# Double-buffering the activation rows of the up projection: two alternating seven-row sets, a shared two-row scratch and per-set store semaphores

A Trainium2 kernel in raw Bass, reviewed for correctness before it was run.

## The reference

~~~python
import math
import jax, jax.numpy as jnp
from jax import lax
import numpy as np
D_MODEL = 1024
BATCH = 1
SEQ = 1024
DEPTH = 1
CHUNK = 64
D_MIX = D_MODEL
POOL_WIDTH = D_MIX // 2
POOL_WINDOWS = (2, 4, 8, 16)
POOL_GROUPS = len(POOL_WINDOWS)
POOL_CH = POOL_WIDTH // POOL_GROUPS
HEAD_DIM = 64
N_Q_HEADS = (D_MIX - POOL_WIDTH) // HEAD_DIM
N_KV_HEADS = 2
Q_PER_KV = N_Q_HEADS // N_KV_HEADS
WINDOW = 128
N_WIN_CHUNKS = WINDOW // CHUNK
D_FF = 4 * D_MODEL
Q_WIDTH = N_Q_HEADS * HEAD_DIM
KV_WIDTH = N_KV_HEADS * HEAD_DIM
IN_WIDTH = POOL_WIDTH + Q_WIDTH + 2 * KV_WIDTH
NORM_EPS = 1e-6
MASK_VALUE = -1e30
kernel_name = "hybrid_pool_swa_sink_alibi_trunk"
def rms_norm(x, g):
    xf = x.astype(jnp.float32)
    y = xf * lax.rsqrt(jnp.mean(xf * xf, axis=-1, keepdims=True) + NORM_EPS)
    return (y * g.astype(jnp.float32)).astype(x.dtype)
def alibi_slopes(n_heads):
    return jnp.asarray([2.0 ** (-8.0 * (h + 1) / n_heads) for h in range(n_heads)], dtype=jnp.float32)
def pool_mixer(u, pool_w, pool_scale):
    B, S, _ = u.shape
    ug = u.reshape(B, S, POOL_GROUPS, POOL_CH).astype(jnp.float32)
    cs = jnp.pad(jnp.cumsum(ug, axis=1), ((0, 0), (1, 0), (0, 0), (0, 0)))
    t = jnp.arange(S)
    outs = []
    for g, w in enumerate(POOL_WINDOWS):
        csg = cs[:, :, g]
        lo = jnp.maximum(t + 1 - w, 0)
        win_sum = csg[:, t + 1] - csg[:, lo]
        count = jnp.minimum(t + 1, w).astype(jnp.float32)[None, :, None]
        outs.append(win_sum / count - ug[:, :, g])
    pooled = jnp.stack(outs, axis=2).astype(u.dtype)
    mixed = jnp.einsum('bsgc,gcd->bsgd', pooled, pool_w)
    return mixed.reshape(B, S, POOL_WIDTH) * pool_scale
def swa_sink_attention(q, k, v, q_norm_g, k_norm_g, sinks):
    B, S = q.shape[:2]
    NC = S // CHUNK
    q = rms_norm(q, q_norm_g)
    k = rms_norm(k, k_norm_g)
    qc = q.reshape(B, NC, CHUNK, N_KV_HEADS, Q_PER_KV, HEAD_DIM)
    kc = k.reshape(B, NC, CHUNK, N_KV_HEADS, HEAD_DIM)
    vc = v.reshape(B, NC, CHUNK, N_KV_HEADS, HEAD_DIM)
    def band(xc):
        shifted = []
        for r in range(N_WIN_CHUNKS - 1, -1, -1):
            shifted.append(jnp.pad(xc, ((0, 0), (r, 0), (0, 0), (0, 0), (0, 0)))[:, :NC])
        return jnp.concatenate(shifted, axis=2)
    kb, vb = band(kc), band(vc)
    KL = N_WIN_CHUNKS * CHUNK
    s = jnp.einsum('bnikgd,bnjkd->bnkgij', qc, kb,
                   preferred_element_type=jnp.float32) * (1.0 / math.sqrt(HEAD_DIM))
    i_pos = jnp.arange(CHUNK)[:, None] + (N_WIN_CHUNKS - 1) * CHUNK
    j_pos = jnp.arange(KL)[None, :]
    dist = jnp.abs(i_pos - j_pos).astype(jnp.float32)
    slopes = alibi_slopes(N_Q_HEADS).reshape(N_KV_HEADS, Q_PER_KV)
    s = s - slopes[:, :, None, None] * dist
    key_chunk = jnp.arange(NC)[:, None] - (N_WIN_CHUNKS - 1) + jnp.arange(KL)[None, :] // CHUNK
    valid = key_chunk >= 0
    s = jnp.where(valid[None, :, None, None, None, :], s, MASK_VALUE)
    sink = sinks.astype(jnp.float32).reshape(N_KV_HEADS, Q_PER_KV)[None, None, :, :, None, None]
    m = jnp.maximum(jnp.max(s, axis=-1, keepdims=True), sink)
    p = jnp.exp(s - m)
    p = p / (jnp.sum(p, axis=-1, keepdims=True) + jnp.exp(sink - m))
    o = jnp.einsum('bnkgij,bnjkd->bnikgd', p.astype(vb.dtype), vb)
    return o.reshape(B, S, Q_WIDTH)
def setup_inputs(seed: int = 0) -> dict:
    key = jax.random.key(seed)
    ks = jax.random.split(key, 12)
    f32 = jnp.float32
    x = jax.random.normal(ks[0], (BATCH, SEQ, D_MODEL), f32)
    norm1_g = 1.0 + 0.05 * jax.random.normal(ks[1], (DEPTH, D_MODEL), f32)
    w_in = jax.random.normal(ks[2], (DEPTH, D_MODEL, IN_WIDTH), f32) * D_MODEL ** -0.5
    pool_w = jax.random.normal(ks[3], (DEPTH, POOL_GROUPS, POOL_CH, POOL_CH), f32) * POOL_CH ** -0.5
    pool_scale = 1.0 + 0.1 * jax.random.normal(ks[4], (DEPTH, POOL_WIDTH), f32)
    q_norm_g = 1.0 + 0.05 * jax.random.normal(ks[5], (DEPTH, HEAD_DIM), f32)
    k_norm_g = 1.0 + 0.05 * jax.random.normal(ks[6], (DEPTH, HEAD_DIM), f32)
    sinks = 0.5 * jax.random.normal(ks[7], (DEPTH, N_Q_HEADS), f32)
    w_out = jax.random.normal(ks[8], (DEPTH, D_MIX, D_MODEL), f32) * D_MIX ** -0.5
    norm2_g = 1.0 + 0.05 * jax.random.normal(ks[9], (DEPTH, D_MODEL), f32)
    w_up = jax.random.normal(ks[10], (DEPTH, D_MODEL, D_FF), f32) * D_MODEL ** -0.5
    w_down = jax.random.normal(ks[11], (DEPTH, D_FF, D_MODEL), f32) * D_FF ** -0.5
    return {"x": x, "norm1_g": norm1_g, "w_in": w_in, "pool_w": pool_w,
            "pool_scale": pool_scale, "q_norm_g": q_norm_g, "k_norm_g": k_norm_g,
            "sinks": sinks, "w_out": w_out, "norm2_g": norm2_g,
            "w_up": w_up, "w_down": w_down}
def reference(x, norm1_g, w_in, pool_w, pool_scale, q_norm_g, k_norm_g, sinks,
              w_out, norm2_g, w_up, w_down):
    B, S, _ = x.shape
    for l in range(DEPTH):
        h = rms_norm(x, norm1_g[l])
        proj = jnp.einsum('bsd,de->bse', h, w_in[l])
        u = proj[..., :POOL_WIDTH]
        q = proj[..., POOL_WIDTH:POOL_WIDTH + Q_WIDTH].reshape(B, S, N_Q_HEADS, HEAD_DIM)
        k = proj[..., POOL_WIDTH + Q_WIDTH:POOL_WIDTH + Q_WIDTH + KV_WIDTH].reshape(B, S, N_KV_HEADS, HEAD_DIM)
        v = proj[..., POOL_WIDTH + Q_WIDTH + KV_WIDTH:].reshape(B, S, N_KV_HEADS, HEAD_DIM)
        a = pool_mixer(u, pool_w[l], pool_scale[l])
        b = swa_sink_attention(q, k, v, q_norm_g[l], k_norm_g[l], sinks[l])
        x = x + jnp.einsum('bse,ed->bsd', jnp.concatenate([a, b], axis=-1), w_out[l])
        h2 = rms_norm(x, norm2_g[l])
        hid = jnp.square(jax.nn.relu(jnp.einsum('bsd,df->bsf', h2, w_up[l])))
        x = x + jnp.einsum('bsf,fd->bsd', hid, w_down[l])
    return x
_drawn_inputs = setup_inputs
def setup_inputs(seed=0):
    import zlib
    import numpy as np
    out = dict(_drawn_inputs(seed))
    spreads = {}
    factors = {'q_norm_g': 7.525, 'k_norm_g': 7.373, 'sinks': 8.0}
    for name, (base, spread) in spreads.items():
        noise = np.random.default_rng([zlib.crc32(name.encode()), seed]).standard_normal(out[name].shape)
        drawn = base * np.exp(spread * noise) if base else spread * noise
        out[name] = __import__('jax').numpy.asarray(drawn.astype(out[name].dtype))
    for name, factor in factors.items():
        out[name] = (out[name] * factor).astype(out[name].dtype)
    return out
~~~

## The kernel before

This version passed the check below.

Parts that the change does not touch are left out, as marked.

~~~python
import concourse.bass as bass
from concourse import mybir
from contextlib import ExitStack
F32 = mybir.dt.float32
F32R = mybir.dt.float32r
BF16 = mybir.dt.bfloat16
ALU = mybir.AluOpType
ACT = mybir.ActivationFunctionType
AX = mybir.AxisListType
P = 128
BANK = 512
HI, LO = 0, 1
def hybrid_trunk(nc, x, x_T, columns, w_in, pool_w, w_out, norm2_g, w_up, w_down, out):
    SEQ, D = x.shape[1], x.shape[2]
    IN_W = w_in.shape[2]
    GROUPS = pool_w.shape[1]
    POOL_W = GROUPS * P
    HD = 64
    NQ = (IN_W - POOL_W - 2 * P) // HD
    D_FF = w_up.shape[2]
    CHUNK = HD
    Q_W = NQ * HD
    KT = D // P
    NT = SEQ // P
    NCH = 2 * NT
    PAIRS = NQ // 2
    WINDOWS = [2 << g for g in range(GROUPS)]
    HALO = WINDOWS[-1]
    EPS = 1e-6
    MASK = -1e30
    NF = D_FF // P
    NCK = NF // 2
    HALF = SEQ // 2
    KH = KT // 2
    ORDER = [h * KH + m for m in range(KH) for h in range(2)]
# ... lines 36 to 42 left out
    x1_keep = nc.dram_tensor("x1_keep", [NT, P, D], F32, kind="Internal").ap()
    h_keep = nc.dram_tensor("h_keep", [7, NCK, P, HALF], F32, kind="Internal").ap()
    with ExitStack() as ctx:
        def sem(name):
            return ctx.enter_context(nc.semaphore(name))
        base = nc.sbuf_base + -nc.sbuf_base % 64
        def place(name, kb, shape, dtype):
            t = nc.alloc_sbuf_tensor_at(name, shape, dtype, offset=base + kb * 1024)
            return t[tuple(slice(None) for _ in shape)]
        X_AT = {(0, 1): 0, (0, 0): 16, (1, 0): 32, (1, 1): 48}
        xs = {q: place(f"xs{q[0]}{q[1]}", kb, [P, 2, KH, HALF], F32R) for q, kb in X_AT.items()}
        def act(part, kh, t, parts=slice(0, P)):
            return xs[kh, t // KH][parts, part, :, (t % KH) * P:(t % KH + 1) * P]
        def act_f(part, kh, t, parts=slice(0, P)):
            return act(part, kh, t, parts).bitcast(F32)
        WGT = 2 * KT * IN_W
        wgt = place("wgt", 64, [P, WGT], F32R)
        w_in_s = wgt[:, :].rearrange("p (k h e) -> p k h e", k=KT, h=2)
        w_out_s = wgt[:, 0:2 * KT * D].rearrange("p (k h n) -> p k h n", k=KT, h=2)
        FREE = 16320
        mem = place("mem", 144, [P, FREE], F32)
        at = [0]
        def take(words):
            a = at[0]
            at[0] += words
            assert at[0] <= FREE
            return a
        def view(a, words):
            return mem[:, a:a + words]
        KV_W = 2 * P
        UB = HALO + P
# ... lines 74 to 103 left out
        W_OUT_SLOT = [0, 1, 2, 3, 4, 0, 1, 4]
# ... lines 105 to 115 left out
        NH = NQ + 2
        minus_half = small(NH)
        edge = small(GROUPS * HALO).rearrange("p (g j) -> p g j", g=GROUPS)
        ssq, var, rinv = small(2 * NT), small(2 * NT), small(2 * NT)
        h_ssq, h_var, h_rinv = small(NH), small(NH), small(NH)
        pair = lambda: [small(PAIRS) for _ in range(2)]
        smax, neg_max, sink_gap, sink_exp, row_sum, denom, inv_den = (pair() for _ in range(7))
        t_op = {m: place(f"t_{m}", kb, [P, 2, KH, HALF], F32R) for m, kb in (("M6", 64), ("M4", 80), ("M5", 96))}
        t_pair = place("t_pair", 144, [P, KH, 4, KH, P], F32)
        ring = [place(f"ring{i}", kb, [P, 2, KH, P], F32R) for i, kb in enumerate((128, 132, 112, 116, 120, 124))]
        raw = [place(f"raw{i}", kb, [P, KT, 2 * P], F32) for i, kb in enumerate((176, 136))]
        w_diff = [place(f"w_diff{i}", 184 + 2 * i, [P, KH, P], F32) for i in range(2)]
        u_one, u_seven, u_two = ([place(f"{n}{i}", kb + 2 * i, [P, HALF], F32) for i in range(2)]
                                 for n, kb in (("u_one", 188), ("u_seven", 192), ("u_two", 196)))
        h_buf = place("h_buf", 144, [P, 9, HALF], F32)
        d_raw = {"B11": place("d_raw11", 64, [P, NCK, BANK], F32), "B12": place("d_raw12", 32, [P, NCK, BANK], F32),
                 "B22": place("d_raw22", 96, [P, NCK, BANK], F32)}
        d_raw["B21"] = d_raw["B12"]
        s_in = [place(f"s_in{i}", kb, [P, 2, HALF], F32) for i, kb in enumerate((200, 176, 180))]
        s_op = [place(f"s_op{i}", kb, [P, 2, 2, HALF], F32R) for i, kb in enumerate((16, 0, 136))]
        b_op = [place(f"b_op{i}", kb, [P, 2, 2, BANK], F32R) for i, kb in enumerate((24, 8, 128))]
        b_sum = [place(f"b_sum{i}", kb, [P, 2, BANK], F32) for i, kb in enumerate((184, 188))]
        bank = [ctx.enter_context(nc.psum_tensor(f"bank{i}", [P, BANK], F32)) for i in range(8)]
        KV_B, Q_B, U_B = 2, 3, 4
        XT_B = [[5, 6], [1, 7]]
        UT_B, QT_B, KT_B = 0, 1, 7
        MIX_B, SC_B, OUT_B = 0, [5, 6], 7
        TOK_B = [2, 3, 4, 0]
        cols_in, pool_map_in, x_tok_in = sem("cols_in"), sem("pool_map_in"), sem("x_tok_in")
        xT_in = [sem(f"xT_in{i}") for i in range(2)]
        resid_in = [sem(f"resid_in{i}") for i in range(NT)]
        norm2_in = sem("norm2_in")
        w_in_in = [sem(f"w_in_in{i}") for i in range(6)]
        w_out_in = [sem(f"w_out_in{i}") for i in range(5)]
        stored = sem("stored")
        x1_kept = [sem(f"x1_kept{m}") for m in range(KH)]
        raw_in = [sem(f"raw_in{i}") for i in range(2)]
        h_first_kept, h_rest_kept = sem("h_first_kept"), sem("h_rest_kept")
        d_in = {q: [sem(f"d_in_{q}_{i}") for i in range(8)] for q in ("B11", "B12", "B22", "B21")}
        s_in_landed = [sem(f"s_in_landed{i}") for i in range(3)]
        x1_back = [sem(f"x1_back{i}") for i in range(2)]
        zeroed, setup_pool, setup_dve, setup_done = sem("zeroed"), sem("setup_pool"), sem("setup_dve"), sem("setup_done")
        pads_ready = sem("pads_ready")
        sumsq_ready, var_ready, rinv_ready, x_norm_ready = sem("sumsq_ready"), sem("var_ready"), sem("rinv_ready"), sem("x_norm_ready")
        xT_done, xT_hi, xT_lo = sem("xT_done"), sem("xT_hi"), sem("xT_lo")
        w_in_hi, w_in_lo = sem("w_in_hi"), sem("w_in_lo")
        rows_hi, rows_lo = sem("rows_hi"), sem("rows_lo")
        in_done = sem("in_done")
        kv_done, q_done = sem("kv_done"), sem("q_done")
        kv_copied, q_copied, u_copied = sem("kv_copied"), sem("q_copied"), sem("u_copied")
# ... lines 166 to 182 left out
        b12_kept, t_step, t_hi, t_lo = sem("b12_kept"), sem("t_step"), sem("t_hi"), sem("t_lo")
        up_done, act_read, dve_read = sem("up_done"), sem("act_read"), sem("dve_read")
        relu_done, h_ready, h_sum = sem("relu_done"), sem("h_ready"), sem("h_sum")
        op_hi, op_lo, b_summed = sem("op_hi"), sem("op_lo"), sem("b_summed")
        dn_group, dn_done, dn_evac = sem("dn_group"), sem("dn_done"), sem("dn_evac")
        KV_COLS, Q_COLS, U_COLS = slice(POOL_W + Q_W, IN_W), slice(POOL_W, POOL_W + Q_W), slice(0, POOL_W)
        PIECES = {0: (KV_COLS, Q_COLS, U_COLS), 1: (slice(POOL_W, IN_W), U_COLS)}
        def w_pieces(k):
            return PIECES.get(k, (slice(0, IN_W),))
        def w_count(k, cols=U_COLS):
            done = sum(len(w_pieces(j)) for j in range(k))
            return done + 1 + min(i for i, c in enumerate(w_pieces(k)) if c.start <= cols.start and cols.stop <= c.stop)
        NTOK = 2 * NT
        FIRST_XT = [(0, 0), (0, 1), (1, 0), (1, 1)]
        UP = ("M1", "M7", "M6", "M4", "M5", "M2", "M3")
        X_OP = {"M1": xs[0, 0], "M2": xs[1, 0], "M3": xs[1, 1], "M7": xs[0, 1], **t_op}
        SEQ = ([(c, m) for c in range(2) for m in ("M1", "M2")] + [(c, "M7") for c in range(2)]
               + [(0, "M6"), (0, "M4"), (0, "M5"), (1, "M6"), (0, "M3"), (1, "M4"), (1, "M5"), (2, "M1"), (1, "M3")]
               + [(c, m) for c in range(2, NCK) for m in UP if (c, m) != (2, "M1")])
        N_UP = len(SEQ)
        PQR = ((3, 5, 2), (0, 6, 4))
        A22, E, A11, C, DD, SA, SB, A12, A21 = range(9)
        def done_at(c, m):
            return SEQ.index((c, m)) + 1
        def act_at(c, m):
            return sum(1 for d in SEQ[:done_at(c, m)] if d[1] in ("M1", "M7", "M6", "M3"))
        def xt_bank(T, i):
            return bank[XT_B[T % 2][i]]
        def xT_count(T, i):
            return FIRST_XT.index((T, i)) + 1 if T < 2 else 2 * T + i + 1
        def weight_block(n):
            c, m = SEQ[n]
            r = raw[c % 2]
            return {"M1": r[:, 0:KH, 0:P], "M6": r[:, 0:KH, 0:P], "M2": r[:, KH:KT, 0:P], "M3": r[:, KH:KT, 0:P],
                    "M5": r[:, 0:KH, P:2 * P], "M4": r[:, KH:KT, P:2 * P], "M7": w_diff[c % 2]}[m]
        DOWN = ((SA, "B11", None, None, ((1, 0, ALU.add), (1, 1, ALU.subtract))),
# ... lines 219 to 224 left out
        SUMMED = [p for p in range(7) if DOWN[p][2]]
        NG = NCK // 2
        DOWN_BANK = ((3, 5, 2, 1), (0, 6, 4, 7))
        def group_rows(q, g):
            return d_raw[q][:, 2 * g:2 * g + 2, :]
        def tile(t):
            return slice(t * P, (t + 1) * P)
        block = ctx.enter_context(nc.Block())
        @block.sync
        def _(sp):
# ... lines 235 to 246 left out
            def load_w_out(k):
# ... lines 248 to 251 left out
                if k < KT // 2:
                    sp.dma_start(dst, w_out_k[k]).then_inc(done, 16)
                else:
                    for s in range(2):
                        r = POOL_W + (s * PAIRS + k - KT // 2) * HD
                        sp.dma_start(dst[s * HD:(s + 1) * HD, :], w_out[0, r:r + HD, :]).then_inc(done, 16)
            def load_raw(c):
                sp.dma_start(raw[c % 2], w_up_k[:, :, c * 2 * P:(c + 1) * 2 * P]).then_inc(raw_in[c % 2], 16)
            def keep_x1(t):
                sp.wait_ge(tok_added, 2 * t + 2)
                sp.dma_start(x1_keep[ORDER[t]], resid[t]).then_inc(x1_kept[t // 2], 16)
            def keep_h(c):
                sp.wait_ge(h_sum, 5 * c + 3)
                sp.dma_start(h_keep[0:5, c].rearrange("i p n -> p i n"), h_buf[:, 0:5, :]).then_inc(h_first_kept, 16)
                sp.wait_ge(h_sum, 5 * c + 5)
                sp.dma_start(h_keep[5:7, c].rearrange("i p n -> p i n"), h_buf[:, 5:7, :]).then_inc(h_rest_kept, 16)
            def load_s(G):
                p, g = divmod(G, NG)
                if p == 0:
                    sp.wait_ge(h_rest_kept, 16 * (2 * g + 2))
                elif G == NG:
                    sp.wait_ge(h_first_kept, 16 * NCK)
                if G in (1, 2):
                    sp.wait_ge(w_lo, done_at(NCK - 2, "M3"))
                elif G >= 3:
                    sp.wait_ge(op_lo, 2 * (G - 3) + 1)
                sp.dma_start(s_in[G % 3], h_keep[DOWN[p][0], 2 * g:2 * g + 2].rearrange("j p n -> p j n")).then_inc(
                    s_in_landed[G % 3], 16)
            def load_d(q, g):
                i, k = int(q[1]) - 1, int(q[2]) - 1
                js = slice(2 * g, 2 * g + 2)
                sp.dma_start(d_raw[q][:, js, :], w_down_i[i][:, js, k * BANK:(k + 1) * BANK]).then_inc(d_in[q][g], 16)
            def bring_x1(t):
                sp.dma_start(resid[t], x1_keep[t]).then_inc(x1_back[t // KH], 16)
# ... lines 286 to 331 left out
            for t in range(NT):
                keep_x1(t)
            for c in range(NCK):
                if c == NCK - 1:
                    for G in range(3):
                        load_s(G)
# ... lines 338 to 345 left out
                    for g in range(5, 8):
                        load_d("B11", g)
                if c + 2 < NCK:
                    sp.wait_ge(w_lo, done_at(c, "M3"))
                    load_raw(c + 2)
                keep_h(c)
            sp.wait_ge(up_done, N_UP)
            sp.wait_ge(dve_read, 3 * NCK)
            for G in range(5, 7 * NG):
                load_s(G)
                if G == 5:
                    for g in range(3):
                        load_d("B12", g)
                if 6 <= G < 11:
                    load_d("B12", G - 3)
                if G == 5:
                    sp.wait_ge(h_rest_kept, 16 * NCK)
                    sp.wait_ge(h_first_kept, 16 * NCK)
                    for m in range(KH):
                        sp.wait_ge(x1_kept[m], 32)
                if 5 <= G < 9:
                    bring_x1(KH + G - 5)
                if 10 <= G < 18:
                    load_d("B22", G - 10)
                if 15 <= G < 19:
                    bring_x1(G - 15)
                if 26 <= G < 34:
                    sp.wait_ge(b_summed, 2 * NG)
                    load_d("B21", G - 26)
                if G == 4 * NG + 6:
# ... lines 376 to 388 left out
        def _(pool):
            nc.gpsimd.memset(ident, 0.0).then_inc(setup_pool, 1)
            nc.gpsimd.memset(minus_half, -0.5).then_inc(setup_pool, 1)
            pool.wait_ge(setup_pool, 2)
            nc.gpsimd.affine_select(out=ident, in_=ident, compare_op=ALU.not_equal, fill=1.0, base=0,
                                    pattern=[[-1, P]], channel_multiplier=1).then_inc(setup_pool, 1)
            for s in range(2):
                pool.wait_ge(setup_pool, 3 + s)
                nc.gpsimd.iota(dist[s * HD:(s + 1) * HD, :], [[-1, P]], base=CHUNK, channel_multiplier=1,
                               allow_small_or_imprecise_dtypes=True).then_inc(setup_pool, 1)
            pool.wait_ge(setup_pool, 5)
            nc.gpsimd.iota(edge, [[0, GROUPS], [1, HALO]], base=1, channel_multiplier=0,
                           allow_small_or_imprecise_dtypes=True).then_inc(setup_pool, 1)
            pool.wait_ge(setup_pool, 6)
            def inverse_rms(T):
                pool.wait_ge(sumsq_ready, T + 1)
                nc.gpsimd.tensor_scalar(out=var[:, T:T + 1], in0=ssq[:, T:T + 1], scalar1=1.0 / D, scalar2=EPS,
                                        op0=ALU.mult, op1=ALU.add).then_inc(var_ready, 1)
                pool.wait_ge(var_ready, T + 1)
                nc.gpsimd.tensor_tensor(out=rinv[:, T:T + 1], in0=var[:, T:T + 1], in1=minus_half[:, 0:1],
                                        op=ALU.pow).then_inc(rinv_ready, 1)
            def window_sums(t):
                pool.wait_ge(u_T_ready, t + 1)
                if t == 0:
                    pool.wait_ge(pads_ready, 2)
                if t >= 1:
                    pool.wait_ge(mix_done, t)
                sums = [(win_a, 0, u_T, 0, 0, 1), (win_b, 0, win_a, 1, 1, 2),
                        (win_a, 2, win_b, 1, 2, 4), (win_b, 2, win_a, 3, 3, 8)]
                for n, (dst, d0, src, s0, g0, shift) in enumerate(sums):
                    cnt, lo = GROUPS - g0, 2 * shift - 1
                    if n:
                        pool.wait_ge(win_step, 4 * t + n)
                    nc.gpsimd.tensor_tensor(out=dst[:, d0:d0 + cnt, lo:UB], in0=src[:, s0:s0 + cnt, lo:UB],
                                            in1=src[:, s0:s0 + cnt, lo - shift:UB - shift],
                                            op=ALU.add).then_inc(win_step, 1)
            def head_squares(t):
                pool.wait_ge(q_copied, t + 1)
                pool.wait_ge(kv_copied, t + 1)
                qk = qkv[:, 0:Q_W + P]
                nc.gpsimd.tensor_tensor(out=squares, in0=qk, in1=qk, op=ALU.mult).then_inc(squares_ready, 1)
            def head_inverse_rms(t):
                pool.wait_ge(h_ssq_ready, t + 1)
                nc.gpsimd.tensor_scalar(out=h_var, in0=h_ssq, scalar1=1.0 / HD, scalar2=EPS,
                                        op0=ALU.mult, op1=ALU.add).then_inc(h_var_ready, 1)
                pool.wait_ge(h_var_ready, t + 1)
                nc.gpsimd.tensor_tensor(out=h_rinv, in0=h_var, in1=minus_half, op=ALU.pow).then_inc(h_rinv_ready, 1)
            def weight_sums(c, first=True, last=True):
                r = raw[c % 2]
                w11, w12, w21, w22 = (r[:, k:k + KH, f:f + P] for f in (0, P) for k in (0, KH))
                if first:
                    pool.wait_ge(raw_in[c % 2], 16 * (c // 2 + 1))
                    if c >= 2:
                        pool.wait_ge(w_lo, done_at(c - 2, "M7"))
                    nc.gpsimd.tensor_tensor(out=w_diff[c % 2], in0=w11, in1=w21, op=ALU.subtract).then_inc(w_diff_ready, 1)
                    pool.wait_ge(w_diff_ready, c + 1)
                    nc.gpsimd.tensor_tensor(out=w21, in0=w21, in1=w22, op=ALU.add).then_inc(w_one_ready, 1)
                if last:
                    pool.wait_ge(w_one_ready, c + 1)
                    pool.wait_ge(w_lo, done_at(c, "M1"))
                    nc.gpsimd.tensor_tensor(out=w11, in0=w21, in1=w11, op=ALU.subtract).then_inc(w_two_ready, 1)
                    pool.wait_ge(w_two_ready, c + 1)
                    pool.wait_ge(w_lo, done_at(c, "M2"))
                    nc.gpsimd.tensor_tensor(out=w12, in0=w12, in1=w11, op=ALU.subtract).then_inc(w_four_ready, 1)
            inverse_rms(0)
            for t in range(NT + 2):
# ... lines 455 to 458 left out
                if t < NT:
                    head_squares(t)
                    head_inverse_rms(t)
                    if t == 0:
                        inverse_rms(1)
                else:
                    inverse_rms(t)
            for T in range(NT + 2, 2 * NT):
                inverse_rms(T)
                if T == 2 * NT - 3:
                    weight_sums(0, last=False)
                if T == 2 * NT - 2:
                    weight_sums(0, first=False)
                    weight_sums(1, last=False)
            weight_sums(1, first=False)
            def down_sum(G):
                p, g = divmod(G, NG)
                _, qa, qb, op, _ = DOWN[p]
                pool.wait_ge(d_in[qa][g], 16)
                pool.wait_ge(d_in[qb][g], 16)
                if G == SUMMED[0] * NG:
                    pool.wait_ge(h_first_kept, 16 * NCK)
                pool.wait_ge(op_lo, 2 * (G - 1))
                nc.gpsimd.tensor_tensor(out=b_sum[G % 2], in0=group_rows(qa, g), in1=group_rows(qb, g),
                                        op=op).then_inc(b_summed, 1)
            for c in range(2, NCK):
                weight_sums(c)
            for p in SUMMED:
                for g in range(NG):
                    down_sum(p * NG + g)
        @block.scalar
        def _(sc):
            def sum_squares(T, src):
                if T >= 1:
                    sc.wait_ge(sumsq_ready, T)
                nc.scalar.activation(junk, src, ACT.Square, accum_out=ssq[:, T:T + 1]).then_inc(sumsq_ready, 1)
            def sum_squares_x(t):
                sc.wait_ge(x_tok_in, 16 * (t + 1))
# ... lines 497 to 504 left out
            def xT_high(T):
                t = ORDER[T - NT]
                paired = T % 2 == 1
                if paired:
                    sc.wait_ge(x1_kept[(T - NT) // 2], 32)
                    sc.wait_ge(xT_done, 2 * (T - NT) + 1)
                    nc.scalar.activation(t_pair[:, (T - NT) // 2, 0],
                                         xt_bank(T, 0)[:, :].rearrange("p (k n) -> p k n", k=4),
                                         ACT.Copy).then_inc(b12_kept, 1)
                for i in ((1,) if paired else range(2)):
                    sc.wait_ge(xT_done, 2 * (T - NT) + i + 1)
                    src = xt_bank(T, i)[:, :].rearrange("p (k n) -> p k n", k=4)
                    nc.scalar.activation(act(HI, i, t), src, ACT.Copy).then_inc(xT_hi, 1)
                if paired:
                    m = (T - NT) // 2
# ... lines 520 to 531 left out
            def w_out_count(k):
                return sum(16 if j < KT // 2 else 32 for j in range(k + 1) if W_OUT_SLOT[j] == W_OUT_SLOT[k])
            def copy_kv(t):
                if t >= 1:
# ... lines 536 to 581 left out
            def attention_high(t):
                sc.wait_ge(pv_done, t + 1)
                src = bank[OUT_B][:, :].rearrange("p (c t i) -> p t c i", c=2, t=PAIRS)
                nc.scalar.activation(act(HI, 1, t).rearrange("p t (c i) -> p t c i", c=2), src, ACT.Copy).then_inc(att_hi, 1)
            def exponentials(t, kv_heads=(0, 1)):
                for s in kv_heads:
# ... lines 588 to 595 left out
            def split_w(n):
# ... lines 597 to 600 left out
                    sc.wait_ge({"M7": w_diff_ready, "M5": w_one_ready, "M6": w_two_ready, "M3": w_four_ready}[m], c + 1)
                if n < 2:
                    sc.wait_ge(in_done, KT * NT)
                elif n < 6:
                    sc.wait_ge(tok_done, 2 * NT)
                else:
                    sc.wait_ge(up_done, n - 5)
                nc.scalar.activation(ring[n % 6][:, HI], weight_block(n), ACT.Copy).then_inc(w_hi, 1)
            def split_t(m):
                sc.wait_ge(t_step, 4 * KH)
                src = t_pair[:, :, ("M5", "M6", "M4").index(m)].rearrange("p m k n -> p k m n")
                nc.scalar.activation(t_op[m][:, HI].rearrange("p k (m n) -> p k m n", n=P), src, ACT.Copy).then_inc(t_hi, 1)
            def square(h):
                nc.scalar.activation(h_buf[:, h, :], h_buf[:, h, :], ACT.Square).then_inc(h_ready, 1)
            def keep_part(c, m):
                src, dst, freed = {"M1": (PQR[c % 2][0], u_one, 3), "M7": (PQR[c % 2][1], u_seven, 2),
                                   "M6": (PQR[c % 2][0], u_two, 1)}[m]
                sc.wait_ge(up_done, done_at(c, m))
                if c >= 2:
                    sc.wait_ge(dve_read, 3 * (c - 2) + freed)
                if m == "M1" and c == 0:
                    sc.wait_ge(rows_lo, KT)
                if m == "M6" and c == 0:
                    sc.wait_ge(xT_done, 2 * NT)
                nc.scalar.activation(dst[c % 2], bank[src][:, :], ACT.Copy).then_inc(act_read, 1)
            def added_z(c, i):
                h = (A12, A22, A11)[i]
                sc.wait_ge(dve_read, 3 * c + i + 1)
                nc.scalar.activation(h_buf[:, h, :], h_buf[:, h, :], ACT.Relu).then_inc(relu_done, 1)
                sc.wait_ge(relu_done, 3 * c + i + 1)
                square(h)
            def chained_z(c):
                sc.wait_ge(up_done, done_at(c, "M3"))
                sc.wait_ge(h_sum, 5 * c)
                nc.scalar.activation(h_buf[:, A21, :], bank[PQR[c % 2][0]][:, :], ACT.Relu).then_inc(act_read, 1)
                sc.wait_ge(act_read, act_at(c, "M3"))
                square(A21)
            def split_operands(G):
                p, g = divmod(G, NG)
                if G < 3:
                    sc.wait_ge(up_done, done_at(NCK - 1, ("M1", "M7", "M5")[G]))
                    if G == 2:
                        sc.wait_ge(w_lo, N_UP)
                elif (G - 2) % NG == 0:
                    sc.wait_ge(dn_done, 4 * ((G - 2) // NG))
                else:
                    sc.wait_ge(dn_group, (G - 3) // NG * (NG - 1) + (G - 3) % NG + 1)
                sc.wait_ge(s_in_landed[G % 3], 16 * (G // 3 + 1))
                nc.scalar.activation(s_op[G % 3][:, HI], s_in[G % 3], ACT.Copy).then_inc(op_hi, 1)
                if p in SUMMED:
                    sc.wait_ge(b_summed, SUMMED.index(p) * NG + g + 1)
                    src = b_sum[G % 2]
                else:
                    sc.wait_ge(d_in[DOWN[p][1]][g], 16)
                    src = group_rows(DOWN[p][1], g)
                nc.scalar.activation(b_op[G % 3][:, HI], src, ACT.Copy).then_inc(op_hi, 1)
            sc.dma_start(cols, columns).then_inc(cols_in, 16)
            x_high(0, (0,))
# ... lines 659 to 742 left out
        def _(dve):
# ... lines 744 to 748 left out
            def xT_low(T):
                t = ORDER[T - NT]
                paired = T % 2 == 1
                for i in ((1,) if paired else range(2)):
                    dve.wait_ge(xT_hi, 2 * T + (1 if paired else i + 1))
                    src = xt_bank(T, i)[:, :].rearrange("p (k n) -> p k n", k=4)
                    nc.vector.tensor_tensor(out=act(LO, i, t), in0=src, in1=act_f(HI, i, t),
# ... lines 756 to 760 left out
            def x_combine(m):
                T = NT + 2 * m + 1
# ... lines 763 to 775 left out
            def normed_x1(t):
                T = NT + t
# ... lines 778 to 795 left out
            def pooled(t):
# ... lines 797 to 803 left out
                for g in range(GROUPS):
                    nc.vector.scalar_tensor_tensor(out=sums[g][:, HALO:UB], in0=sums[g][:, HALO:UB],
                                                   scalar=1.0 / WINDOWS[g], in1=u_T[:, g, HALO:UB],
                                                   op0=ALU.mult, op1=ALU.subtract).then_inc(
                                                       pooled_ready if g == GROUPS - 1 else pool_step, 1)
            def place_values(t):
                dve.wait_ge(kv_copied, t + 1)
# ... lines 811 to 822 left out
            def softmax_head(t, kv_heads=(0, 1)):
                for s in kv_heads:
                    n = 2 * t + s
                    dve.wait_ge(scores_done, n + 1)
                    src = bank[SC_B[s]][:, :].rearrange("p (c t j) -> p c t j", c=2, t=2)
                    dst = scores[s].rearrange("p (c t) j -> p c t j", c=2)
                    slopes = bias[:, 2 * s:2 * s + 2, :]
                    if t == 0:
                        nc.vector.tensor_tensor(out=dst[:, 0, :, CHUNK:], in0=src[:, 0, :, CHUNK:], in1=slopes[:, :, CHUNK:],
                                                op=ALU.add)
                        nc.vector.tensor_tensor(out=dst[:, 1, :, :], in0=src[:, 1, :, :], in1=slopes,
                                                op=ALU.add).then_inc(biased, 1)
                    else:
                        both = slopes.rearrange("p (c t) j -> p c t j", c=1).to_broadcast([P, 2, 2, P])
                        nc.vector.tensor_tensor(out=dst, in0=src, in1=both, op=ALU.add).then_inc(biased, 1)
                    dve.wait_ge(biased, n + 1)
                    nc.vector.reduce_max(smax[s], scores[s], axis=AX.X).then_inc(max_ready, 1)
# ... lines 840 to 864 left out
            def attention_low(t):
                dve.wait_ge(att_hi, t + 1)
                src = bank[OUT_B][:, :].rearrange("p (c t i) -> p t c i", c=2, t=PAIRS)
                hi, lo = (part.rearrange("p t (c i) -> p t c i", c=2) for part in (act_f(HI, 1, t), act(LO, 1, t)))
                nc.vector.tensor_tensor(out=lo, in0=src, in1=hi, op=ALU.subtract).then_inc(att_lo, 1)
            def add_out(G, bank_of_out, t, dh):
                dve.wait_ge(tok_done, G + 1)
# ... lines 872 to 881 left out
            def t_low(m):
                dve.wait_ge(t_hi, ("M6", "M4", "M5").index(m) + 1)
                src = t_pair[:, :, ("M5", "M6", "M4").index(m)].rearrange("p m k n -> p k m n")
                hi, lo = (t_op[m][:, part].rearrange("p k (m n) -> p k m n", n=P) for part in (HI, LO))
                nc.vector.tensor_tensor(out=lo, in0=src, in1=hi.bitcast(F32), op=ALU.subtract).then_inc(t_lo, 1)
            def add_z(c, i):
                src, kept, h = ((PQR[c % 2][1], u_two, A12), (PQR[c % 2][0], u_seven, A22),
                                (PQR[c % 2][2], u_one, A11))[i]
                dve.wait_ge(up_done, done_at(c, ("M4", "M5", "M2")[i]))
                dve.wait_ge(act_read, act_at(c, ("M6", "M7", "M1")[i]))
                if i == 0:
                    dve.wait_ge(h_sum, 5 * c)
                    if c == 0:
                        dve.wait_ge(t_lo, 3)
                elif i == 1:
                    dve.wait_ge(h_first_kept, 16 * c)
                nc.vector.tensor_tensor(out=h_buf[:, h, :], in0=bank[src][:, :], in1=kept[c % 2],
                                        op=ALU.add).then_inc(dve_read, 1)
            def h_add(c, out, a, b, op, squares_at):
                dve.wait_ge(h_ready, 4 * c + squares_at)
                if out in (E, C, DD):
                    if c:
                        dve.wait_ge(h_first_kept, 16 * c)
                elif c:
                    dve.wait_ge(h_rest_kept, 16 * c)
                nc.vector.tensor_tensor(out=h_buf[:, out, :], in0=h_buf[:, a, :], in1=h_buf[:, b, :],
                                        op=op).then_inc(h_sum, 1)
            def operands_low(G):
                p, g = divmod(G, NG)
                dve.wait_ge(op_hi, 2 * G + 1)
                nc.vector.tensor_tensor(out=s_op[G % 3][:, LO], in0=s_in[G % 3], in1=s_op[G % 3][:, HI].bitcast(F32),
                                        op=ALU.subtract).then_inc(op_lo, 1)
                src = b_sum[G % 2] if p in SUMMED else group_rows(DOWN[p][1], g)
                dve.wait_ge(op_hi, 2 * G + 2)
                nc.vector.tensor_tensor(out=b_op[G % 3][:, LO], in0=src, in1=b_op[G % 3][:, HI].bitcast(F32),
                                        op=ALU.subtract).then_inc(op_lo, 1)
            def add_product(p, st):
                dve.wait_ge(dn_done, 4 * p + st + 1)
                outs = DOWN[p][4]
                for n, (i, k, op) in enumerate(outs):
                    dst = resid[KH * i + st][:, k * BANK:(k + 1) * BANK]
                    ins = nc.vector.tensor_tensor(out=dst, in0=dst, in1=bank[DOWN_BANK[p % 2][st]][:, :], op=op)
# ... lines 924 to 938 left out
            def window_edges():
                for g, w in enumerate(WINDOWS):
                    step(nc.vector.tensor_scalar(out=edge[:, g, :], in0=edge[:, g, :], scalar1=float(w), scalar2=None,
                                                 op0=ALU.min))
                step(nc.vector.reciprocal(edge, edge))
                for g, w in enumerate(WINDOWS):
                    step(nc.vector.tensor_scalar(out=edge[:, g, :], in0=edge[:, g, :], scalar1=float(w), scalar2=None,
                                                 op0=ALU.mult))
# ... lines 947 to 1062 left out
            for G in range(2, 7 * NG):
                operands_low(G)
                p, g = divmod(G - 2, NG)
                if p >= 1 and g < 4:
                    if p in (1, 3) and g == 0:
                        dve.wait_ge(x1_back[1 if p == 1 else 0], 16 * KH)
                    add_product(p - 1, g)
            for st in range(4):
                add_product(6, st)
        @block.tensor
        def _(pe):
# ... lines 1074 to 1235 left out
            def up(n):
# ... lines 1237 to 1247 left out
                if c == 0:
                    pe.wait_ge(xT_lo, 4 * NT - 2 if m in ("M1", "M2") else 4 * NT)
                    if m in t_op:
                        pe.wait_ge(t_lo, ("M6", "M4", "M5").index(m) + 1)
                if m == "M1" and c >= 2:
                    pe.wait_ge(act_read, act_at(c - 2, "M3"))
                elif m == "M7" and c >= 2:
                    pe.wait_ge(dve_read, 3 * (c - 2) + 1)
# ... lines 1256 to 1259 left out
                elif m in ("M6", "M4", "M5"):
                    pe.wait_ge(act_read, act_at(c, {"M6": "M1", "M4": "M7", "M5": "M6"}[m]))
                pe.wait_ge(w_lo, n + 1)
                for k in range(KH):
# ... lines 1264 to 1267 left out
            def down(p, g):
                G = p * NG + g
# ... lines 1270 to 1273 left out
                for j, st in tiles:
                    if g == 0 and j == 0 and p >= 2:
                        pe.wait_ge(dn_evac, 4 * (p - 2) + st + 1)
                    if G in (0, NG) and j == 0 and st == 0:
                        pe.wait_ge(dve_read, 3 * (NCK if G else NCK - 1))
                        pe.wait_ge(act_read, 4 * (NCK if G else NCK - 1))
                    last = passes(bank[DOWN_BANK[p % 2][st]][:, :],
                                  [s_op[G % 3][:, part, j, st * P:(st + 1) * P] for part in (HI, LO)],
# ... lines 1282 to 1294 left out
_INS = ["x", "x_T", "columns", "w_in", "pool_w", "w_out", "norm2_g", "w_up", "w_down"]
def kernel(**inputs):
# ... lines 1297 to 1301 left out
    twice = lambda a: np.tile(np.asarray(a)[0], 2)[:, None]
# ... lines 1303 to 1306 left out
    laid["columns"] = np.concatenate(
        [np.asarray(inputs["norm1_g"]).reshape(-1, P).T, np.asarray(inputs["pool_scale"]).reshape(-1, P).T,
         twice(inputs["q_norm_g"]), twice(inputs["k_norm_g"]),
         np.concatenate([np.tile(sinks[i::2], (P // 2, 1)) for i in range(2)])], axis=1)
    arrays, args = {}, []
    for name in _INS:
        a = np.ascontiguousarray(laid[name])
        arrays[f"in_{name}"] = a
        args.append(nc.dram_tensor(f"in_{name}", a.shape, mybir.dt.from_np(a.dtype), kind="ExternalInput").ap())
    shape = arrays["in_x"].shape
    args.append(nc.dram_tensor("out_x", shape, F32, kind="ExternalOutput").ap())
# ... lines 1318 to 1321 left out
~~~

## The change

The up-projection loop kept one nine-row buffer, so chunk c could not refill its rows until chunk c-1's stores to `h_keep` had landed. The change gives the seven stored rows two copies, picked by `c % 2`, and keeps the two rows that are never stored (A12, A21) in a shared scratch. `h_first_kept` and `h_rest_kept` each become a pair of semaphores, one per set. The vector engine then waits for the stores of chunk c-2 instead of c-1, and the stores overlap the next chunk's arithmetic.

~~~diff
--- before.py
+++ after.py
@@ -126,9 +126,10 @@
         raw = [place(f"raw{i}", kb, [P, KT, 2 * P], F32) for i, kb in enumerate((176, 136))]
         w_diff = [place(f"w_diff{i}", 184 + 2 * i, [P, KH, P], F32) for i in range(2)]
         u_one, u_seven, u_two = ([place(f"{n}{i}", kb + 2 * i, [P, HALF], F32) for i in range(2)]
                                  for n, kb in (("u_one", 188), ("u_seven", 192), ("u_two", 196)))
-        h_buf = place("h_buf", 144, [P, 9, HALF], F32)
+        h_mid = place("h_mid", 158, [P, 2, HALF], F32)
+        h_set = [place(f"h_set{i}", kb, [P, 7, HALF], F32) for i, kb in enumerate((144, 162))]
         d_raw = {"B11": place("d_raw11", 64, [P, NCK, BANK], F32), "B12": place("d_raw12", 32, [P, NCK, BANK], F32),
                  "B22": place("d_raw22", 96, [P, NCK, BANK], F32)}
         d_raw["B21"] = d_raw["B12"]
         s_in = [place(f"s_in{i}", kb, [P, 2, HALF], F32) for i, kb in enumerate((200, 176, 180))]
@@ -149,9 +150,9 @@
         w_out_in = [sem(f"w_out_in{i}") for i in range(5)]
         stored = sem("stored")
         x1_kept = [sem(f"x1_kept{m}") for m in range(KH)]
         raw_in = [sem(f"raw_in{i}") for i in range(2)]
-        h_first_kept, h_rest_kept = sem("h_first_kept"), sem("h_rest_kept")
+        h_first_kept, h_rest_kept = ([sem(f"{n}{i}") for i in range(2)] for n in ("h_first_kept", "h_rest_kept"))
         d_in = {q: [sem(f"d_in_{q}_{i}") for i in range(8)] for q in ("B11", "B12", "B22", "B21")}
         s_in_landed = [sem(f"s_in_landed{i}") for i in range(3)]
         x1_back = [sem(f"x1_back{i}") for i in range(2)]
         zeroed, setup_pool, setup_dve, setup_done = sem("zeroed"), sem("setup_pool"), sem("setup_dve"), sem("setup_done")
@@ -201,8 +202,10 @@
                + [(c, m) for c in range(2, NCK) for m in UP if (c, m) != (2, "M1")])
         N_UP = len(SEQ)
         PQR = ((3, 5, 2), (0, 6, 4))
         A22, E, A11, C, DD, SA, SB, A12, A21 = range(9)
+        def h_row(c, h):
+            return h_set[c % 2][:, h, :] if h < 7 else h_mid[:, h - 7, :]
         def done_at(c, m):
             return SEQ.index((c, m)) + 1
         def act_at(c, m):
             return sum(1 for d in SEQ[:done_at(c, m)] if d[1] in ("M1", "M7", "M6", "M3"))
@@ -261,17 +264,19 @@
                 sp.wait_ge(tok_added, 2 * t + 2)
                 sp.dma_start(x1_keep[ORDER[t]], resid[t]).then_inc(x1_kept[t // 2], 16)
             def keep_h(c):
                 sp.wait_ge(h_sum, 5 * c + 3)
-                sp.dma_start(h_keep[0:5, c].rearrange("i p n -> p i n"), h_buf[:, 0:5, :]).then_inc(h_first_kept, 16)
+                sp.dma_start(h_keep[0:5, c].rearrange("i p n -> p i n"), h_set[c % 2][:, 0:5, :]).then_inc(h_first_kept[c % 2], 16)
                 sp.wait_ge(h_sum, 5 * c + 5)
-                sp.dma_start(h_keep[5:7, c].rearrange("i p n -> p i n"), h_buf[:, 5:7, :]).then_inc(h_rest_kept, 16)
+                sp.dma_start(h_keep[5:7, c].rearrange("i p n -> p i n"), h_set[c % 2][:, 5:7, :]).then_inc(h_rest_kept[c % 2], 16)
             def load_s(G):
                 p, g = divmod(G, NG)
                 if p == 0:
-                    sp.wait_ge(h_rest_kept, 16 * (2 * g + 2))
+                    for i in range(2):
+                        sp.wait_ge(h_rest_kept[i], 16 * (g + 1))
                 elif G == NG:
-                    sp.wait_ge(h_first_kept, 16 * NCK)
+                    for i in range(2):
+                        sp.wait_ge(h_first_kept[i], 16 * NCK // 2)
                 if G in (1, 2):
                     sp.wait_ge(w_lo, done_at(NCK - 2, "M3"))
                 elif G >= 3:
                     sp.wait_ge(op_lo, 2 * (G - 3) + 1)
@@ -358,10 +363,11 @@
                         load_d("B12", g)
                 if 6 <= G < 11:
                     load_d("B12", G - 3)
                 if G == 5:
-                    sp.wait_ge(h_rest_kept, 16 * NCK)
-                    sp.wait_ge(h_first_kept, 16 * NCK)
+                    for i in range(2):
+                        sp.wait_ge(h_rest_kept[i], 16 * NCK // 2)
+                        sp.wait_ge(h_first_kept[i], 16 * NCK // 2)
                     for m in range(KH):
                         sp.wait_ge(x1_kept[m], 32)
                 if 5 <= G < 9:
                     bring_x1(KH + G - 5)
@@ -476,9 +482,10 @@
                 _, qa, qb, op, _ = DOWN[p]
                 pool.wait_ge(d_in[qa][g], 16)
                 pool.wait_ge(d_in[qb][g], 16)
                 if G == SUMMED[0] * NG:
-                    pool.wait_ge(h_first_kept, 16 * NCK)
+                    for i in range(2):
+                        pool.wait_ge(h_first_kept[i], 16 * NCK // 2)
                 pool.wait_ge(op_lo, 2 * (G - 1))
                 nc.gpsimd.tensor_tensor(out=b_sum[G % 2], in0=group_rows(qa, g), in1=group_rows(qb, g),
                                         op=op).then_inc(b_summed, 1)
             for c in range(2, NCK):
@@ -609,10 +616,10 @@
             def split_t(m):
                 sc.wait_ge(t_step, 4 * KH)
                 src = t_pair[:, :, ("M5", "M6", "M4").index(m)].rearrange("p m k n -> p k m n")
                 nc.scalar.activation(t_op[m][:, HI].rearrange("p k (m n) -> p k m n", n=P), src, ACT.Copy).then_inc(t_hi, 1)
-            def square(h):
-                nc.scalar.activation(h_buf[:, h, :], h_buf[:, h, :], ACT.Square).then_inc(h_ready, 1)
+            def square(c, h):
+                nc.scalar.activation(h_row(c, h), h_row(c, h), ACT.Square).then_inc(h_ready, 1)
             def keep_part(c, m):
                 src, dst, freed = {"M1": (PQR[c % 2][0], u_one, 3), "M7": (PQR[c % 2][1], u_seven, 2),
                                    "M6": (PQR[c % 2][0], u_two, 1)}[m]
                 sc.wait_ge(up_done, done_at(c, m))
@@ -625,17 +632,17 @@
                 nc.scalar.activation(dst[c % 2], bank[src][:, :], ACT.Copy).then_inc(act_read, 1)
             def added_z(c, i):
                 h = (A12, A22, A11)[i]
                 sc.wait_ge(dve_read, 3 * c + i + 1)
-                nc.scalar.activation(h_buf[:, h, :], h_buf[:, h, :], ACT.Relu).then_inc(relu_done, 1)
+                nc.scalar.activation(h_row(c, h), h_row(c, h), ACT.Relu).then_inc(relu_done, 1)
                 sc.wait_ge(relu_done, 3 * c + i + 1)
-                square(h)
+                square(c, h)
             def chained_z(c):
                 sc.wait_ge(up_done, done_at(c, "M3"))
                 sc.wait_ge(h_sum, 5 * c)
-                nc.scalar.activation(h_buf[:, A21, :], bank[PQR[c % 2][0]][:, :], ACT.Relu).then_inc(act_read, 1)
+                nc.scalar.activation(h_row(c, A21), bank[PQR[c % 2][0]][:, :], ACT.Relu).then_inc(act_read, 1)
                 sc.wait_ge(act_read, act_at(c, "M3"))
-                square(A21)
+                square(c, A21)
             def split_operands(G):
                 p, g = divmod(G, NG)
                 if G < 3:
                     sc.wait_ge(up_done, done_at(NCK - 1, ("M1", "M7", "M5")[G]))
@@ -892,20 +899,20 @@
                 if i == 0:
                     dve.wait_ge(h_sum, 5 * c)
                     if c == 0:
                         dve.wait_ge(t_lo, 3)
-                elif i == 1:
-                    dve.wait_ge(h_first_kept, 16 * c)
-                nc.vector.tensor_tensor(out=h_buf[:, h, :], in0=bank[src][:, :], in1=kept[c % 2],
+                elif i == 1 and c >= 2:
+                    dve.wait_ge(h_first_kept[c % 2], 16 * (c // 2))
+                nc.vector.tensor_tensor(out=h_row(c, h), in0=bank[src][:, :], in1=kept[c % 2],
                                         op=ALU.add).then_inc(dve_read, 1)
             def h_add(c, out, a, b, op, squares_at):
                 dve.wait_ge(h_ready, 4 * c + squares_at)
                 if out in (E, C, DD):
-                    if c:
-                        dve.wait_ge(h_first_kept, 16 * c)
-                elif c:
-                    dve.wait_ge(h_rest_kept, 16 * c)
-                nc.vector.tensor_tensor(out=h_buf[:, out, :], in0=h_buf[:, a, :], in1=h_buf[:, b, :],
+                    if c >= 2:
+                        dve.wait_ge(h_first_kept[c % 2], 16 * (c // 2))
+                elif c >= 2:
+                    dve.wait_ge(h_rest_kept[c % 2], 16 * (c // 2))
+                nc.vector.tensor_tensor(out=h_row(c, out), in0=h_row(c, a), in1=h_row(c, b),
                                         op=op).then_inc(h_sum, 1)
             def operands_low(G):
                 p, g = divmod(G, NG)
                 dve.wait_ge(op_hi, 2 * G + 1)
~~~

## The check

The check is the build for the chip, then a run in the instruction-level simulator with its race detector on. The run must end, and the outputs must be finite and agree with the reference within bounds. The ways it can end:

A. it passes
B. a data race: two accesses to the same memory (SBUF, PSUM or DRAM) that nothing orders, a PSUM bank conflict among them
C. a semaphore race: a wait that different increments can meet, or an increment or clear that is not ordered with a wait and can change what the wait sees
D. deadlock or hang: instructions wait on each other for ever, whether the build finds the cycle, the simulator stops, or the run times out
E. NaN or inf turns up in an output or on the way
F. wrong values: finite, but they differ from the reference by more than the check allows
G. a read of memory that was never written or still holds another tile's data, or an access out of bounds
H. the build refuses the kernel: no space, an operand or instruction that the hardware rules do not allow, or a check of the builder such as low-precision accumulation
I. the chip stops the program with an error

## The review, before the run

**Placement.** HALF is 512, so a row is 2 KiB. `h_set0` is 144–158 KiB, `h_mid` 158–162 and `h_set1` 162–176.
- A12 and A21 keep their old addresses, 158 and 160.
- The new ground is 162–176. It ends where `raw0` begins and lies wholly inside `t_pair`, which is 4·4·4·128 words (32 KiB) at 144–176.
- Anything older there was already overwritten by `t_pair`. No other visible placement uses that range until `bring_x1`.

**`t_pair` against `h_set1`, the place deserving least trust.** The first write into `h_set1` is `add_z(1, 1)`.
- The vector engine has already passed `dve.wait_ge(t_lo, 3)` in `add_z(0, 0)`. All three `t_low` reads are therefore complete.
- Each `t_low` waited on `t_hi`, so the scalar engine's `split_t` reads are complete too.
- Those waited for all 16 `t_step` increments. The `x1_kept` wait precedes the scalar writes to `t_pair`, so the older stores that read `resid` are ordered as well.

**Reuse of a set.** Chunk c writes A22 after `h_first_kept[c % 2] >= 16 * (c // 2)`.
- For c = 2 that is 16 (chunk 0's store), for c = 3 it is 16 on the other semaphore (chunk 1), and for c = 4 it is 32 (chunks 0 and 2).
- A11 follows A22 in vector order, as the `dve_read` count 3c+i+1 requires. E, C and DD repeat the wait.
- SA and SB wait on `h_rest_kept` with the same counts.
- Chunks 0 and 1 need no store wait, because each set is fresh.
- SA and SB of c-2 may still read A22 or A11 after the first store. The `h_sum >= 5 * c` wait in `add_z(c, 0)` covers this.

**Shared scratch.** `add_z(c, 0)` and `chained_z(c)` both wait for `h_sum >= 5 * c`, so all five sums of c-1 have read A12 and A21. No DMA reads these rows.

**Semaphore aliasing.** Chunks c and c+1 can now have stores in flight together, but on different semaphores. On one semaphore, store c+2 is issued only after `h_sum` reaches 5(c+2)+3 or 5(c+2)+5. The sums behind those counts waited for store c in full. Partial increments cannot mix.

**Final counts.** NCK is 16, so each of the four semaphores gets 8 × 16 = 128, and `16 * NCK // 2` is 128.
- In `load_s` with p = 0, group g needs chunks 0 to 2g+1, which is g+1 stores per parity. `16 * (g + 1)` is exact, and g = 7 gives 128.
- At G = NG both `h_first_kept` semaphores are awaited, as they are in `down_sum`. That still protects `b_sum`, which overlays `u_one` and `w_diff`.

**Return of `resid`.** `bring_x1(4)` overwrites 160–164 and later calls cover the rest. It follows the G = 5 waits for all four semaphores at 128. By then every sum and every store from both sets is finished.

**Lost transitive ordering.** The old wait on c-1 could have hidden a dependency. The visible `u_*` reuse has its own `dve_read` wait. Bank reuse for M1 and M7 has its own `act_read` or `dve_read` wait. Weight buffers go by `w_lo` and `raw_in`. The elided branches of `up` cannot be read, but they belong to the same explicit scheme.

**Deadlock.** Every changed vector wait is weaker than before, and the sync and pool waits are equivalent. `load_s(0..2)` ahead of `keep_h(15)` needs chunks up to 5 only.

**Build and numerics.** `h_row` returns `[P, HALF]`, the same shape as the old indexing. The stores see `[P, 5, HALF]` and `[P, 2, HALF]`. Two extra semaphores stay within the 256 on the core, of which some are reserved. Visible callers of `square` pass both arguments. Arithmetic and order of operations are unchanged, and each stored row is written before it is read. The residual risk is an elided line still using an old name.

Chances: A 92%, B 3%, C 1%, D 1%, E 0.5%, F 1%, G 0.5%, H 1%, I 0%.

Forecast: A.

## The result

The version passed the check. It also gave the right result on a Trainium2 chip.

## An earlier try

An earlier version of this change failed with a semaphore race:

~~~text
SemaphoreRace: DVE (I-3896) waits for semaphore $132 h_first_kept >= 224, which can be met by SP (I-271) (incremented it to 224) and also by SP (I-275) (incremented it to 240): on hardware the wait may pass after either.
~~~

From that version to this one:

~~~diff
--- before.py
+++ after.py
@@ -145,19 +145,19 @@
         cols_in, pool_map_in, x_tok_in = sem("cols_in"), sem("pool_map_in"), sem("x_tok_in")
         xT_in = [sem(f"xT_in{i}") for i in range(2)]
         resid_in = [sem(f"resid_in{i}") for i in range(NT)]
         norm2_in = sem("norm2_in")
         w_in_in = [sem(f"w_in_in{i}") for i in range(6)]
         w_out_in = [sem(f"w_out_in{i}") for i in range(5)]
         stored = sem("stored")
         x1_kept = [sem(f"x1_kept{m}") for m in range(KH)]
         raw_in = [sem(f"raw_in{i}") for i in range(2)]
-        h_first_kept, h_rest_kept = sem("h_first_kept"), sem("h_rest_kept")
+        h_first_kept, h_rest_kept = ([sem(f"{n}{i}") for i in range(2)] for n in ("h_first_kept", "h_rest_kept"))
         d_in = {q: [sem(f"d_in_{q}_{i}") for i in range(8)] for q in ("B11", "B12", "B22", "B21")}
         s_in_landed = [sem(f"s_in_landed{i}") for i in range(3)]
         x1_back = [sem(f"x1_back{i}") for i in range(2)]
         zeroed, setup_pool, setup_dve, setup_done = sem("zeroed"), sem("setup_pool"), sem("setup_dve"), sem("setup_done")
         pads_ready = sem("pads_ready")
         sumsq_ready, var_ready, rinv_ready, x_norm_ready = sem("sumsq_ready"), sem("var_ready"), sem("rinv_ready"), sem("x_norm_ready")
         xT_done, xT_hi, xT_lo = sem("xT_done"), sem("xT_hi"), sem("xT_lo")
         w_in_hi, w_in_lo = sem("w_in_hi"), sem("w_in_lo")
         rows_hi, rows_lo = sem("rows_hi"), sem("rows_lo")
@@ -259,27 +259,29 @@
                         r = POOL_W + (s * PAIRS + k - KT // 2) * HD
                         sp.dma_start(dst[s * HD:(s + 1) * HD, :], w_out[0, r:r + HD, :]).then_inc(done, 16)
             def load_raw(c):
                 sp.dma_start(raw[c % 2], w_up_k[:, :, c * 2 * P:(c + 1) * 2 * P]).then_inc(raw_in[c % 2], 16)
             def keep_x1(t):
                 sp.wait_ge(tok_added, 2 * t + 2)
                 sp.dma_start(x1_keep[ORDER[t]], resid[t]).then_inc(x1_kept[t // 2], 16)
             def keep_h(c):
                 sp.wait_ge(h_sum, 5 * c + 3)
-                sp.dma_start(h_keep[0:5, c].rearrange("i p n -> p i n"), h_set[c % 2][:, 0:5, :]).then_inc(h_first_kept, 16)
+                sp.dma_start(h_keep[0:5, c].rearrange("i p n -> p i n"), h_set[c % 2][:, 0:5, :]).then_inc(h_first_kept[c % 2], 16)
                 sp.wait_ge(h_sum, 5 * c + 5)
-                sp.dma_start(h_keep[5:7, c].rearrange("i p n -> p i n"), h_set[c % 2][:, 5:7, :]).then_inc(h_rest_kept, 16)
+                sp.dma_start(h_keep[5:7, c].rearrange("i p n -> p i n"), h_set[c % 2][:, 5:7, :]).then_inc(h_rest_kept[c % 2], 16)
             def load_s(G):
                 p, g = divmod(G, NG)
                 if p == 0:
-                    sp.wait_ge(h_rest_kept, 16 * (2 * g + 2))
+                    for i in range(2):
+                        sp.wait_ge(h_rest_kept[i], 16 * (g + 1))
                 elif G == NG:
-                    sp.wait_ge(h_first_kept, 16 * NCK)
+                    for i in range(2):
+                        sp.wait_ge(h_first_kept[i], 16 * NCK // 2)
                 if G in (1, 2):
                     sp.wait_ge(w_lo, done_at(NCK - 2, "M3"))
                 elif G >= 3:
                     sp.wait_ge(op_lo, 2 * (G - 3) + 1)
                 sp.dma_start(s_in[G % 3], h_keep[DOWN[p][0], 2 * g:2 * g + 2].rearrange("j p n -> p j n")).then_inc(
                     s_in_landed[G % 3], 16)
             def load_d(q, g):
                 i, k = int(q[1]) - 1, int(q[2]) - 1
                 js = slice(2 * g, 2 * g + 2)
@@ -356,20 +358,21 @@
             sp.wait_ge(dve_read, 3 * NCK)
             for G in range(5, 7 * NG):
                 load_s(G)
                 if G == 5:
                     for g in range(3):
                         load_d("B12", g)
                 if 6 <= G < 11:
                     load_d("B12", G - 3)
                 if G == 5:
-                    sp.wait_ge(h_rest_kept, 16 * NCK)
-                    sp.wait_ge(h_first_kept, 16 * NCK)
+                    for i in range(2):
+                        sp.wait_ge(h_rest_kept[i], 16 * NCK // 2)
+                        sp.wait_ge(h_first_kept[i], 16 * NCK // 2)
                     for m in range(KH):
                         sp.wait_ge(x1_kept[m], 32)
                 if 5 <= G < 9:
                     bring_x1(KH + G - 5)
                 if 10 <= G < 18:
                     load_d("B22", G - 10)
                 if 15 <= G < 19:
                     bring_x1(G - 15)
                 if 26 <= G < 34:
@@ -474,19 +477,20 @@
                     weight_sums(0, first=False)
                     weight_sums(1, last=False)
             weight_sums(1, first=False)
             def down_sum(G):
                 p, g = divmod(G, NG)
                 _, qa, qb, op, _ = DOWN[p]
                 pool.wait_ge(d_in[qa][g], 16)
                 pool.wait_ge(d_in[qb][g], 16)
                 if G == SUMMED[0] * NG:
-                    pool.wait_ge(h_first_kept, 16 * NCK)
+                    for i in range(2):
+                        pool.wait_ge(h_first_kept[i], 16 * NCK // 2)
                 pool.wait_ge(op_lo, 2 * (G - 1))
                 nc.gpsimd.tensor_tensor(out=b_sum[G % 2], in0=group_rows(qa, g), in1=group_rows(qb, g),
                                         op=op).then_inc(b_summed, 1)
             for c in range(2, NCK):
                 weight_sums(c)
             for p in SUMMED:
                 for g in range(NG):
                     down_sum(p * NG + g)
         @block.scalar
@@ -891,28 +895,28 @@
                 src, kept, h = ((PQR[c % 2][1], u_two, A12), (PQR[c % 2][0], u_seven, A22),
                                 (PQR[c % 2][2], u_one, A11))[i]
                 dve.wait_ge(up_done, done_at(c, ("M4", "M5", "M2")[i]))
                 dve.wait_ge(act_read, act_at(c, ("M6", "M7", "M1")[i]))
                 if i == 0:
                     dve.wait_ge(h_sum, 5 * c)
                     if c == 0:
                         dve.wait_ge(t_lo, 3)
                 elif i == 1 and c >= 2:
-                    dve.wait_ge(h_first_kept, 16 * (c - 1))
+                    dve.wait_ge(h_first_kept[c % 2], 16 * (c // 2))
                 nc.vector.tensor_tensor(out=h_row(c, h), in0=bank[src][:, :], in1=kept[c % 2],
                                         op=ALU.add).then_inc(dve_read, 1)
             def h_add(c, out, a, b, op, squares_at):
                 dve.wait_ge(h_ready, 4 * c + squares_at)
                 if out in (E, C, DD):
                     if c >= 2:
-                        dve.wait_ge(h_first_kept, 16 * (c - 1))
+                        dve.wait_ge(h_first_kept[c % 2], 16 * (c // 2))
                 elif c >= 2:
-                    dve.wait_ge(h_rest_kept, 16 * (c - 1))
+                    dve.wait_ge(h_rest_kept[c % 2], 16 * (c // 2))
                 nc.vector.tensor_tensor(out=h_row(c, out), in0=h_row(c, a), in1=h_row(c, b),
                                         op=op).then_inc(h_sum, 1)
             def operands_low(G):
                 p, g = divmod(G, NG)
                 dve.wait_ge(op_hi, 2 * G + 1)
                 nc.vector.tensor_tensor(out=s_op[G % 3][:, LO], in0=s_in[G % 3], in1=s_op[G % 3][:, HI].bitcast(F32),
                                         op=ALU.subtract).then_inc(op_lo, 1)
                 src = b_sum[G % 2] if p in SUMMED else group_rows(DOWN[p][1], g)
                 dve.wait_ge(op_hi, 2 * G + 2)
~~~

## Why

**One semaphore per set, the place the earlier try decides.** That try already had `h_set`, but both sets' stores counted on a single `h_first_kept`, and the vector engine waited `dve.wait_ge(h_first_kept, 16 * (c - 1))`. The reported value 224 gives c = 15. That wait is meant for the first 14 stores, chunks 0 to 13.

Chunk 14's store raises the same semaphore from 224 to 240. SP may issue it once `h_sum` reaches 5·14+3. `add_z(15, 0)` waits for `h_sum` at 75, so that point is already past when chunk 15 waits. Two stores can then be in flight on one count, and SP I-271 and SP I-275 are the two candidates the tool names.

The Trainium skill's DMA page explains the harm: engines of one DMA finish separately, so a later DMA's increments can fill the count of an earlier one. A22 of the set could then be overwritten while chunk 13's store still reads it.

**Why the pair repairs it.** `keep_h(c)` now increments `h_first_kept[c % 2]`, and the wait is `16 * (c // 2)`. When chunk c waits, the stores issued on that semaphore are at most those of c-2, c-4 and so on, c // 2 in number, and the wait asks for all of them. Store c waits for `h_sum` at 5c+3, and the vector engine reaches that only after passing its own wait. No later increment can meet it. `h_rest_kept` follows the same argument with 5c+5.

The version before needed no pair. It waited for `16 * c`, all the stores issued so far, and the next store depended on that wait.

**Counts.** NCK is 16, so each semaphore ends at 8·16 = 128, which is `16 * NCK // 2`. In `load_s`, group g needs chunks up to 2g+1, g+1 stores per parity, hence `16 * (g + 1)`.

The small values awaited late are safe too. After `keep_h(14)` SP is behind, through `h_sum`, sums that waited for at least 96 on each semaphore, and `load_s(0)` to `load_s(2)` ask for at most 48. After `keep_h(15)` it is behind sums that waited for 112 on each, and `load_s(5)` asks for 96.

Had the old `16 * (c - 1)` been kept with the pair, chunk 3 would wait for 32 where only 16 can arrive. Vector would wait on SP's next store, which waits on vector's sums: a hang (not run). Keeping `16 * NCK` in a final wait would ask for 256 of 128 (not run).

**Shared scratch.** A12 and A21 have one copy in `h_mid`. The first writer of each row in a chunk, `add_z(c, 0)` for A12 and `chained_z(c)` for A21, waits for `h_sum` at 5c, so every sum of the previous chunk has read them. No store reads these rows. Dropping these waits because the other rows are doubled would remove the explicit order between the previous chunk's sums and chunk c's writes (not run).

**New ground.** `h_set1` covers 162–176 KiB, inside `t_pair` (144–176) and ending at `raw0`. `dve.wait_ge(t_lo, 3)` in `add_z(0, 0)` puts the last `t_pair` reads ahead of chunk 1.

**Not settled.** The earlier report names one wait. It does not say which of chunk 15's waits with value 224 it was, nor why earlier chunks are not named. No run shows whether `h_rest_kept` raced as well, since one report is printed. No timing is shown, so whether the stores now overlap better is open.

## On a chip

This version also gave the right result on a Trainium2 chip. That result does not by itself show that every run's timing would do the same. The Trainium skill's DMA page says increments of two in-flight DMAs on one semaphore can mix, so a correct chip run would not by itself have cleared the earlier single-semaphore form. That form was not run on a chip, as far as is shown.

## The review in hindsight

The forecast was right, and the deciding step was the paragraph on semaphore aliasing: "Chunks c and c+1 can now have stores in flight together, but on different semaphores." It then closed the remaining case on one semaphore: "store c+2 is issued only after `h_sum` reaches 5(c+2)+3 or 5(c+2)+5", with those sums behind the wait for store c. That is precisely the property the earlier try lacked and the race detector reported. The parity counts (8 stores, 128, `16 * (g + 1)`) were worked out with numbers and agree with the code.

One real flaw is small. "`bring_x1(4)` overwrites 160–164" states an address for `resid` that no printed line gives. The conclusion does not need it, because the G = 5 waits on all four semaphores precede every `bring_x1` in that loop.

The review ranked the `t_pair` overlay as least trustworthy. The earlier failure suggests that the store counts deserved at least as much suspicion; both were checked.

## What to carry to other kernels

When a buffer that DMAs read gains a second copy, check the completion semaphore as well as the buffer: two transfers may now be in flight on a count that held one before. For each wait, check whether a later increment can be issued before the increments it counts are known to have landed. One semaphore per slot helps here; then check that the slot's next transfer is ordered after the wait. After splitting a semaphore, recompute every wait on it, including the final totals and waits by other engines. Rows left with a single copy still need the old ordering.
